# A change to a kernel

A Trainium2 kernel in Tile. Each change is traced through the code before it is run; then its result is given, and at the end why.

## The inputs

From the reference program:

~~~python
D_MODEL = 2048
BATCH = 1
SEQ = 256
DEPTH = 4
GRID_W = 64
CTX_LEN = 256
N_MIXERS = 3
D_BRANCH = D_MODEL
NORM_EPS = 1e-6
FOURIER_GROUPS = 8
HEAD_DIM = 64
N_HEADS = D_BRANCH // HEAD_DIM
N_KV_HEADS = 4
GQA_GROUP = N_HEADS // N_KV_HEADS
WINDOW = 128
BLOCK = 128
BAND = 3 * BLOCK
ROPE_BASE = 10000.0
ATTN_SCALE = HEAD_DIM ** -0.5
NEG_INF = -1e30
ATTN_IN = (N_HEADS + 2 * N_KV_HEADS) * HEAD_DIM + D_BRANCH
CONV_WIDTH = 31
N_FOURIER_LAYERS = (DEPTH + 2) // 3
N_ATTN_LAYERS = (DEPTH + 1) // 3
N_CONV_LAYERS = DEPTH // 3
kernel_name = 'hybrid_fourier_window_conformer_dit'
_drawn_inputs = setup_inputs
def setup_inputs(seed: int = 0) -> dict:
    key = jax.random.key(seed)
    ks = jax.random.split(key, 20)
    f32 = jnp.float32
    def nrm(k, shape, s):
        return jax.random.normal(k, shape, f32) * s
    d, e = D_MODEL, D_BRANCH
    return {
        'x': nrm(ks[0], (BATCH, SEQ, d), 1.0),
        'c': nrm(ks[1], (BATCH, d), 1.0),
        'ctx': nrm(ks[2], (BATCH, CTX_LEN, d), 1.0),
        'c_ctx': nrm(ks[3], (d,), 1.0),
        'norm_g': 1.0 + nrm(ks[4], (DEPTH, d), 0.05),
        'ada_w': nrm(ks[5], (DEPTH, d, 3 * d), 0.5 * d ** -0.5),
        'ada_b': nrm(ks[6], (DEPTH, 3 * d), 0.02),
        'four_w_in': nrm(ks[7], (N_FOURIER_LAYERS, d, 2 * e), d ** -0.5),
        'four_w_out': nrm(ks[8], (N_FOURIER_LAYERS, e, d), e ** -0.5),
        'attn_w_in': nrm(ks[9], (N_ATTN_LAYERS, d, ATTN_IN), d ** -0.5),
        'attn_sink': nrm(ks[10], (N_ATTN_LAYERS, N_HEADS), 0.5),
        'attn_w_out': nrm(ks[11], (N_ATTN_LAYERS, e, d), e ** -0.5),
        'conv_w_in': nrm(ks[12], (N_CONV_LAYERS, d, 3 * e), d ** -0.5),
        'conv_dw_w': nrm(ks[13], (N_CONV_LAYERS, CONV_WIDTH, e), CONV_WIDTH ** -0.5),
        'conv_dw_b': nrm(ks[14], (N_CONV_LAYERS, e), 0.02),
        'conv_ln_g': 1.0 + nrm(ks[15], (N_CONV_LAYERS, e), 0.05),
        'conv_ln_b': nrm(ks[16], (N_CONV_LAYERS, e), 0.02),
        'conv_w_out': nrm(ks[17], (N_CONV_LAYERS, e, d), e ** -0.5),
        'final_g': 1.0 + nrm(ks[18], (d,), 0.05),
    }
def setup_inputs(seed=0):
    import zlib
    import numpy as np
    out = dict(_drawn_inputs(seed))
    spreads = {}
    factors = {'ctx': 4.026,
     'norm_g': 3.09,
     'ada_b': 2.86,
     'attn_sink': 64.0,
     'conv_dw_b': 8.0,
     'conv_ln_g': 7.604,
     'conv_ln_b': 25.312}
    for name, (base, spread) in spreads.items():
        noise = np.random.default_rng([zlib.crc32(name.encode()), seed]).standard_normal(out[name].shape)
        drawn = base * np.exp(spread * noise) if base else spread * noise
        out[name] = __import__('jax').numpy.asarray(drawn.astype(out[name].dtype))
    for name, factor in factors.items():
        out[name] = (out[name] * factor).astype(out[name].dtype)
    return out
~~~

## The kernel

This version passes the check below. Parts that the changes do not touch are left out, as marked.

~~~python
import math
from contextlib import ExitStack
import numpy as np
import concourse.bass as bass
import concourse.tile as tile
from concourse import mybir
from concourse.masks import make_identity
from concourse._compat import with_exitstack
F32 = mybir.dt.float32
F32R = mybir.dt.float32r
BF16 = mybir.dt.bfloat16
AF = mybir.ActivationFunctionType
ALU = mybir.AluOpType
AX = mybir.AxisListType
PSUM = bass.MemoryType.PSUM
P = 128
D = 2048
KT = D // P
EPS = 1e-6
TAPS = 31
# ... lines 21 to 30 stand in the diff
SV = 26
SV1 = 28
SV2 = 22
LASTK = 1
WI = 5
OWN = 1
BS = 3
BS3 = 0
JZ = 8
A0Z = 2
PB1 = 0
# ... lines 42 to 49 stand in the diff
RP = 300
RP2 = 0
FH = 300
FJ = 3
FK = 0
NS1 = 2
TZ = 3
AWB = 4
RB = 4
# ... lines 59 to 64 stand in the diff
               conv_dw_b, conv_ln_g, conv_ln_b, conv_w_out, final_g, dft, rope, maskc, out):
    nc = tc.nc
    mm = nc.tensor.matmul
    cp = ctx.enter_context(tc.tile_pool(name="cp", bufs=1))
    wp = ctx.enter_context(tc.tile_pool(name="wp", bufs=1))
    ps_rs = ctx.enter_context(tc.tile_pool(name="ps_rs", bufs=1, space=PSUM))
    def rs_bank(n="rsb"):
        return ps_rs.tile([P, 512], F32, tag="rs", name=nm(n))
    def pool(st, name, space=None):
        kw = {} if space is None else {"space": space}
        return st.enter_context(tc.tile_pool(name=name, bufs=1, reuse_waits="tile", **kw))
    uid = [0]
    def nm(s):
        uid[0] += 1
        return f"{s}_{uid[0]}"
    def tmp(shape=(P, 512), dt=F32):
        return wp.tile(list(shape), dt, tag="tmp", bufs=TB, name=nm("tmp"))
    ident = cp.tile([P, P], F32, name="ident")
    make_identity(nc, ident)
    ones = cp.tile([P, P], F32, name="ones")
    nc.vector.memset(ones[:], 1.0)
    eps_t = cp.tile([P, 1], F32, name="eps_t")
    nc.vector.memset(eps_t[:], EPS)
    sel = cp.tile([P, 2], F32, name="sel")
    for o in range(2):
        nc.vector.tensor_reduce(sel[:, o:o + 1], ident[:, o:o + 97:32], axis=AX.X, op=ALU.add)
    sel8 = cp.tile([P, 8], F32, name="sel8")
    nc.vector.tensor_copy(sel8[:].rearrange("p (g o) -> p g o", g=4),
                          ident[:].rearrange("p (g r) -> p g r", g=4)[:, :, 0:2])
    one0 = cp.tile([P, 32], F32, name="one0")
    nc.gpsimd.memset(one0[:], 0.0)
    nc.gpsimd.memset(one0[:, 0:1], 1.0)
    csil = cp.tile([P, KT, 2], F32, name="csil")
    csil0 = cp.tile([P, 4, 32], F32, tag="csil0", name="csil0")
    nc.gpsimd.memset(csil0[:], 0.0)
    adabT = cp.tile([P, 192], F32, name="adabT")
    ngT = cp.tile([P, 64], F32, name="ngT")
    colT = cp.tile([P, 64], F32, name="colT")
    modc = [cp.tile([P, 48, 2 if l < 2 else 1], F32, name=f"modc{l}") for l in range(4)]
    def rows_T(dst, srcs, q=nc.scalar):
        n = sum(s.shape[0] for s in srcs)
        t = tmp((P, P))
        o = 0
        for s in srcs:
            q.dma_start(t[o:o + s.shape[0], :], s)
            o += s.shape[0]
        pt = rs_bank("rt")
        nc.tensor.transpose(pt[:, :n], t[:n, :], ident[:n, :n])
        if dst is not None:
            nc.vector.tensor_copy(dst, pt[:, :n])
        return pt
    def w_rows(w, k0, c0, n=2):
        return w[k0 * P:(k0 + n) * P, c0:c0 + 512].rearrange("(k p) c -> p k c", p=P)
    def w_pairs(w, g, c0):
        return w[g * 256:(g + 1) * 256, c0:c0 + 512].rearrange("(p e) c -> p e c", e=2)
    wbox = [None, None, 0, None, 0]
    every = [0, 0]
    def w_piece(src, deint=False, lo_eng=None, n=2, prio=SPLIT_PRIO):
        pl, nb = wbox[0], 2
        if wbox[3] is not None:
            wbox[4] += 1
            if wbox[4] % 3 == 1:
                pl, nb = wbox[3], 1
        raw = pl.tile([P, 2, 512], F32, tag="raw", bufs=nb, name=nm("raw"))
        if isinstance(src, list):
            for b, v in enumerate(src):
                nc.sync.dma_start(raw[:, :, b * 256:(b + 1) * 256], v)
        else:
            nc.sync.dma_start(raw[:, 0:n, :], src)
        pl, nb = wbox[0], 2
        if wbox[1] is not None:
            wbox[2] += 1
            if wbox[2] % 3 == 1:
                pl, nb = wbox[1], 1
        hi = pl.tile([P, 2, 512], F32R, tag="whi", bufs=nb, name=nm("whi"))
        lo = pl.tile([P, 2, 512], F32R, tag="wlo", bufs=nb, name=nm("wlo"))
        if deint:
            iv = raw[:, 0:n, :].rearrange("p k (g i e) -> p (k g) i e", g=2, e=2)
            hv = hi[:, 0:n, :].rearrange("p k (g e i) -> p (k g) i e", g=2, e=2)
            lv = lo[:, 0:n, :].rearrange("p k (g e i) -> p (k g) i e", g=2, e=2)
        else:
            iv, hv, lv = raw[:], hi[:], lo[:]
        eng = lo_eng or nc.vector
        if every[0] and lo_eng is None:
            every[1] += 1
            if every[1] % every[0] == 0:
                eng = nc.gpsimd
        with tc.high_priority(offset=prio):
            parts = n if eng is nc.vector else 1
            h = iv.shape[1] // parts
            for a in range(parts):
                c = slice(a * h, (a + 1) * h)
                nc.scalar.copy(hv[:, c], iv[:, c])
                eng.tensor_sub(lv[:, c], iv[:, c], hv[:, c].bitcast(F32))
        return hi, lo
    def gemm_T(outs, piece, rhs, kts, pump=None, span=(0, KT), n=2):
        for i, kt in enumerate(kts):
            whi, wlo = piece(kt)
            for ci, (o, first) in enumerate(outs):
                for k in range(n):
                    hh, hl = rhs(kt + k)
                    a, b = whi[:, k, ci * P:(ci + 1) * P], wlo[:, k, ci * P:(ci + 1) * P]
                    st = first and kt + k == span[0]
                    mm(o, a, hh, start=st, stop=False, skip_group_check=True)
                    mm(o, a, hl, start=False, stop=False, skip_group_check=True)
                    mm(o, b, hh, start=False, stop=kt + k == span[1] - 1, skip_group_check=True)
            if pump:
                pump()
    def outs4(banks):
        return [(b[:], True) for b in banks]
    def outs2(banks):
        return [(b[:, 256 * h:256 * h + 256], h == 0) for b in banks for h in range(2)]
    def gemm_N(accs, piece, lhs, kts, pump=None):
        for i, kt in enumerate(kts):
            whi, wlo = piece(kt)
            for m, acc in enumerate(accs):
                for k in range(2):
                    hh, hl = lhs(kt + k, m)
                    st = kt + k == 0
                    mm(acc[:], hh, whi[:, k, :], start=st, stop=False)
                    mm(acc[:], hh, wlo[:, k, :], start=False, stop=False)
                    mm(acc[:], hl, whi[:, k, :], start=False, stop=kt + k == KT - 1)
            if pump:
                pump()
    def ada_tiles(k, n, j, pl, pa):
        w = 2 * P * n
        for q in range(4):
            if j == 0 and q > 1:
                aw = wp.tile([P, D // 2], F32, tag="aw", bufs=AWB, name=nm("aw"))[:].rearrange("p (k c) -> p k c", k=4)
            else:
                aw = pl.tile([P, 4, 512], F32, tag="aw", bufs=2, name=nm("aw"))
            for i in range(2):
                c0 = (1 - i) * D + P * k
                nc.sync.dma_start(aw[:, :, i * P * n:(i + 1) * P * n],
                                  ada_w[0, q * 512:(q + 1) * 512, c0:c0 + P * n].rearrange("(k p) c -> p k c", p=P))
            for g in range(4):
                cs = csil[:, 4 * q + g, :] if q else csil0[:, g, :]
                mm(pa[32 * g:32 * g + cs.shape[-1], :w], cs, aw[:, g, :w],
# ... lines 203 to 205 left out
        with tc.high_priority(offset=FH if j < FJ else 0):
            a = tmp()
            nc.scalar.copy(a[:, :w], pa[:, :w])
            for i in range(2 * n):
                mm(pa[:, 2 * i:2 * i + 2], a[:, i * P:(i + 1) * P], sel[:], start=True, stop=True)
            for i, c0 in enumerate((16 + k, k)):
                dst = modc[0][:, c0:c0 + n, :]
                nc.vector.tensor_add(dst, pa[:, 2 * n * i:2 * n * (i + 1)].rearrange("p (k o) -> p k o", o=2),
                                     adabT[:, c0:c0 + n].unsqueeze(2).to_broadcast([P, n, 2]))
                if i == 0:
                    nc.vector.scalar_tensor_tensor(dst, dst, 1.0, ngT[:, k:k + n].unsqueeze(2).to_broadcast([P, n, 2]),
                                                   op0=ALU.add, op1=ALU.mult)
        yield
    def ada_group(l, s, st):
        pa = acc = None
        for kt in range(KT):
            aw = st.get(l, s, kt)
            if st.pe:
                fp = pa is None
# ... lines 225 to 232 stand in the diff
            else:
                cc = csil[:, kt, 0:1]
                fd = acc is None
                if fd:
                    acc = cp.tile([P, D], F32, tag="adacc", name=nm("adacc"))
                w = D // 2
                for i in range(2):
                    cs = slice(w * i, w * i + w)
                    if fd:
                        ins = nc.vector.tensor_scalar(acc[:, cs], aw[i][:], cc, None, op0=ALU.mult)
                    else:
                        ins = nc.vector.scalar_tensor_tensor(acc[:, cs], aw[i][:], cc, acc[:, cs],
                                                             op0=ALU.mult, op1=ALU.add)
                    if ada_v.behind is not None:
                        tc.add_manual_dep(ins.ins, ada_v.behind.ins.name,
                                          mybir.DependencyInfo(mybir.DependencyClass.NoSync, mybir.DependencyReason.DATA),
                                          reason="the start of a layer goes first")
                        ada_v.behind = None
            yield
        no = 2 if acc is None else 1
        if acc is not None:
            fp = pa is None
            if fp:
                pa = rs_bank("pa")
            for g in range(4):
                mm(pa[32 * g:32 * g + 32, :], one0[:], acc[:, 512 * g:512 * g + 512],
                   start=fp, stop=True, skip_group_check=True)
        a = tmp()
        nc.scalar.copy(a[:], pa[:])
        for j in range(4):
            mm(pa[:, 8 * j:8 * j + 8], a[:, j * P:(j + 1) * P], sel8[:], start=True, stop=True, skip_group_check=True)
        no = min(no, 2 if l < 2 else 1)
        dst = modc[l][:, 16 * s:16 * s + 16, 0:no]
        c0 = 48 * l + 16 * s
        for o in range(no):
            dv = modc[l][:, 16 * s:16 * s + 16, o].rearrange("p (g j) -> p g j", g=4)
            nc.vector.tensor_add(dv, pa[:, :32].rearrange("p (j g o) -> p g j o", g=4, o=2)[:, :, :, o],
                                 adabT[:, c0:c0 + 16].rearrange("p (g j) -> p g j", g=4))
        if s == 1:
            g = ngT[:, 16 * l:16 * l + 16].unsqueeze(2).to_broadcast([P, 16, no])
            nc.vector.scalar_tensor_tensor(dst, dst, 1.0, g, op0=ALU.add, op1=ALU.mult)
        yield
    psa_box = [None]
    class Stream:
# ... lines 277 to 280 left out
        def get(self, l, s, kt):
            aw = []
            for h in range(2):
                t = wp.tile([P, D // 2], F32, tag="aw", bufs=AWB, name=nm("aw"))
                c0 = s * D + h * (D // 2)
                nc.sync.dma_start(t[:], ada_w[l, kt * P:(kt + 1) * P, c0:c0 + D // 2])
# ... lines 287 to 291 left out
        def pump(self, k):
# ... lines 293 to 303 left out
        def plan(self, quarters, steps):
            self.rate = max(0.0, (4 * quarters - self.done) / steps)
            self.goal = 4 * quarters
        def step(self):
            if self.done < self.goal:
                self.pump(self.rate)
            elif self.open:
                self.close()
        def until(self, l, s):
            need = KT * (self.todo.index((l, s)) + 1)
            self.credit = 0.0
            self.pump(max(0, need - self.done))
            if self.done == need:
                self.close()
    ada_a = Stream(True, [(0, 2), (1, 0), (1, 1)])
    ada_v = Stream(False, [(1, 2)] + [(l, s) for l in (2, 3) for s in range(3)])
    def shift(l, kt, o):
        return modc[l][:, kt, o:o + 1]
    def scale(l, kt, o):
# ... lines 323 to 329 stand in the diff
        dg = tmp()
        nc.vector.tensor_scalar(dg[:, :P], ident[:], r[:, 0:1], None, op0=ALU.mult)
# ... lines 332 to 337 stand in the diff
        nc.scalar.copy(rs[:], pt[:, :256])
        return rs
    class Stats:
        def __init__(self, tag="ss", eng=None, late=False):
# ... lines 342 to 349 stand in the diff
            elif self.k:
                self.eng.tensor_add(self.ss[:], self.ss[:], dst[:, :256])
            self.k += 1
            if self.late:
                return
            if self.k == KT - LASTK:
                self.pt = rs_bank("pss")
                self.col(self.ss)
            elif self.k > KT - LASTK:
                self.col(dst)
        def flush(self):
            self.pt = rs_bank("pss")
            for i, t in enumerate([self.ss] + self.last):
                self.col(t, i == 0, i == len(self.last))
        def col(self, t, first=None, stop=None):
            first = self.k == KT - LASTK if first is None else first
            stop = self.k == KT if stop is None else stop
            for m in range(2):
                mm(self.pt[:, m:m + 1], t[:, m * P:(m + 1) * P], ones[:, 0:1],
# ... lines 369 to 376 stand in the diff
    built = [None]
    def build_h(xt, rs, l, kt, o, hh, hl):
        t = tmp()
        n = xt.shape[-1]
        nc.vector.scalar_tensor_tensor(t[:, :n], xt, scale(l, kt, o), rs, op0=ALU.mult, op1=ALU.mult)
        nc.scalar.activation(hh, t[:, :n], AF.Identity, bias=shift(l, kt, o), scale=1.0)
        built[0] = nc.vector.scalar_tensor_tensor(hl, t[:, :n], shift(l, kt, o), hh.bitcast(F32),
# ... lines 384 to 391 stand in the diff
            self.l, self.rs, self.done = l, None, 0
            t = cp.tile([P, 128], F32, tag="csil0", name=nm("sh"))
            self.sh, self.col = t[:, 0:2 * KT].rearrange("p (k r) -> p k r", r=2), t[:, 64:68]
            sv = modc[l][:, 0:16, 0]
# ... lines 396 to 402 stand in the diff
            nc.scalar.copy(hx[kt][:, :, 256:WX], self.sh[:, kt, :].unsqueeze(2).to_broadcast([P, 2, WX - 256]))
        def rhs(self, kt):
            return hx[kt][:, 0, :], hx[kt][:, 1, :]
        def norm(self, st):
            with tc.high_priority(offset=CH):
                st.flush()
                r = wp.tile([P, 4], F32, tag="rcol", bufs=2, name=nm("rcol"))
                nc.scalar.activation(r[:, :2], st.cols()[:, 0:2], AF.Sqrt, bias=eps_t[:], scale=1.0 / D)
                nc.vector.reciprocal(r[:, :2], r[:, :2])
                dg = tmp()
                nc.scalar.mul(dg[:, :P], ident[:], r[:, 0:1])
                nc.scalar.mul(dg[:, P:2 * P], ident[:], r[:, 1:2])
            yield
            with tc.high_priority(offset=CH):
                self.prs = rs_bank("prs")
                mm(self.prs[:, :256], ones[:], dg[:, :256], start=True, stop=True)
                self.rs = cp.tile([P, 256], F32, tag="ss", name=nm("rstd"))
                nc.scalar.copy(self.rs[:], self.prs[:, :256])
# ... lines 421 to 427 stand in the diff
            nc.scalar.copy(col, bank[:, 256:257])
            t = tmp()
            nc.vector.tensor_mul(t[:, :256], bank[:, 0:256], self.rs[:])
            nc.scalar.activation(dst, t[:, :256], func, bias=col, scale=1.0)
    def boundary(st, l, hold=False):
        def build(kt, rs):
            build_h(xT[kt][:], rs, l, kt, 0, *new_hx(kt))
        def first(prs):
            build(0, prs)
            build(1, prs)
        with tc.high_priority(offset=CH):
            rs = st.rstd(first)
            for kt in range(2, HPK):
                build(kt, rs[:])
        ada_v.behind = built[0]
        if hold:
            yield
        for kt in range(HPK, KT):
            build(kt, rs[:])
    def split(hh, hl, src):
        nc.scalar.copy(hh, src)
        nc.vector.tensor_sub(hl, src, hh.bitcast(F32))
    xT = [cp.tile([P, 256], F32, name=f"xT{k}") for k in range(KT)]
    def load_dft(pl):
        raw = tmp()
        raw2 = tmp()
# ... lines 454 to 459 left out
    def fourier_u(accs, tabs, wk, psd, ys, w, dtag):
# ... lines 461 to 464 left out
        for t, b in zip(u2, accs[2:]):
            nc.scalar.copy(t[:], b[:])
        for s in range(w // 256):
            if s:
                us = split_r(u2)
            bs = [psd.tile([P, 512], F32, tag=dtag, bufs=2, name=nm("pb")) for _ in range(2)]
            for g in range(2):
                yield
                for p in range(2):
                    cs = slice(g * 256 + p * P, g * 256 + p * P + P)
                    o = bs[p][:, 256 * g:256 * g + 256]
                    for m, (uh, ul) in enumerate(us):
                        mm(o, uh[:, cs], tm[0][m], start=m == 0, stop=False)
                        mm(o, uh[:, cs], tm[1][m], start=False, stop=False)
                        mm(o, ul[:, cs], tm[0][m], start=False, stop=m == 1)
            t2 = tmp()
            nc.scalar.copy(t2[:], bs[1][:])
            b = [tmp(), tmp()]
            for t, op in zip(b, (ALU.add, ALU.subtract)):
                with tc.high_priority(offset=RP2):
# ... lines 485 to 488 left out
            for e, (bh, bl) in enumerate(bsp):
# ... lines 490 to 492 left out
                for q, ks in enumerate((slice(0, 258), slice(258, 512))):
                    tq = slice(e * 256 + q * P, e * 256 + q * P + P)
                    mm(pm[:, ks], th[:, tq], bh[:, ks], start=True, stop=False)
                    mm(pm[:, ks], th[:, tq], bl[:, ks], start=False, stop=False)
# ... lines 497 to 533 left out
    hxp = ctx.enter_context(tc.tile_pool(name="hxp", bufs=1, reuse_waits="tile"))
# ... lines 535 to 545 left out
    psD = pool(l0, "psD0", PSUM)
    psa_box[0] = pool(l0, "psada0", PSUM)
# ... lines 548 to 554 left out
        return ada_tiles(*steps[j], j, aw0, psa_box[0].tile([P, 512], F32, tag="ada", name=nm("pa")))
# ... lines 556 to 564 left out
    def to_channels(s, w):
        for i, t in enumerate(nat[s]):
# ... lines 567 to 573 left out
            if m:
                for kk in range(w // 256):
                    pt = psA.tile([P, 512], F32, tag="acc", bufs=4, name=nm("pxt"))
# ... lines 577 to 588 left out
        with tc.high_priority(offset=CH):
# ... lines 590 to 600 left out
    rs = [to_channels(0, 1024), None]
    wi = four_w_in[0]
# ... lines 603 to 605 left out
    h0 = [(hxp.tile([P, 512], F32R, tag=f"hx{k}", name=nm("hh")),
           hp.tile([P, 512], F32R, tag=f"hl{k}", name=nm("hl"))) for k in range(KT)]
# ... lines 608 to 613 left out
        for kt in range(steps[j][0], sum(steps[j])):
# ... lines 615 to 618 left out
    for o in range(2):
        if o:
            rs[1] = to_channels(1, 512)
        cs = slice(256 * o, 256 * o + 256)
        with tc.high_priority(offset=CH):
            h_start(0, (o,))
        for cg in range(4):
            if cg % 2:
                next(nxt)
            banks = [psA.tile([P, 512], F32, tag="acc", bufs=4, name=nm("accz")) for _ in range(2)]
            for ci, (oo, first) in enumerate(outs2(banks)):
                hh, hl = (t[:, cs] for t in h0[0])
# ... lines 631 to 648 left out
        for cg in range(4):
# ... lines 650 to 653 left out
            accs = [psA.tile([P, 512], F32, tag="acc", bufs=4, name=nm("accz")) for _ in range(4)]
# ... lines 655 to 672 left out
    wk = pool(l0, "wk0")
    tabs = load_dft(wk)
    rbox[0] = wk
    yh = [None] * KT
    def split_y0(kt):
        yh[kt] = (hxp.tile([P, 512], F32R, tag=f"hx{kt}", name=nm("yh")),
# ... lines 679 to 688 left out
    for cg in range(4):
        accs = [psA.tile([P, 512], F32, tag="acc", bufs=4, name=nm("accu")) for _ in range(4)]
# ... lines 691 to 708 left out
    st, stc = Stats(), Stats("ssc")
    def res0(accs, cg, o):
        for ci in range(4):
            kt = 4 * cg + ci
            dst, sc = (cTk(kt), stc) if o else (xT[kt][:], st)
# ... lines 714 to 716 left out
    for cg in range(4):
        accs = [psA.tile([P, 512], F32, tag="acc", bufs=4, name=nm("acco")) for _ in range(4)]
        def piece(kt):
# ... lines 720 to 723 left out
        if cg == 3:
            sqrt_table(st.ss[:, 0:1])
            tail = {kt: piece(kt) for kt in range(KT - 4, KT, 2)}
            for o in range(2):
                cs = slice(256 * o, 256 * o + 256)
# ... lines 729 to 738 left out
    for _ in bnd:
# ... lines 740 to 743 left out
    wk = pool(l1, "wk1")
# ... lines 745 to 773 left out
    wi = attn_w_in[0]
    at = ExitStack()
# ... lines 776 to 778 left out
    pump1 = ada_v.step
# ... lines 780 to 782 left out
        return psA.tile([P, 512], F32, tag="acc", bufs=3, name=nm(n))
# ... lines 784 to 791 left out
    def do_q(g):
        accs = [accA("accq") for _ in range(2)]
# ... lines 794 to 803 left out
        for i in range(4):
            pt = psT("pqt")
# ... lines 806 to 814 left out
    def do_kv():
        for kt in range(KT):
            build_h(cTk(kt), rsc[:], 1, kt, 1, hc[kt // 2][:, 0, kt % 2, :], hc[kt // 2][:, 1, kt % 2, :])
        pt = psT("sinkp")
        mm(pt[:, :32], ones[0:1, :], sk1[:], start=True, stop=True)
        nc.vector.tensor_scalar(nsink[:], pt[:, :32], -1.0, None, op0=ALU.mult)
        accs = [accA("acckv"), psSS("acckv"), psSS("acckv"), psS.tile([P, 512], F32, tag="o", name="acckv")]
        gemm_N(accs, lambda kt: w_piece(w_rows(wi, kt, D)), lhs1, range(0, KT, 2))
        for m in range(4):
# ... lines 824 to 835 left out
            for hl, dst in ((0, kTh), (1, kTl)):
                pt = psT("pkt")
# ... lines 838 to 843 left out
    on = [None] * 16
    npt = [0]
    def do_attn(g, qT):
# ... lines 847 to 850 left out
        for i in range(4):
            pTs = []
            for h in (2 * i, 2 * i + 1):
# ... lines 854 to 856 left out
                for m in range(2):
# ... lines 858 to 868 left out
                    pt = psT("ppt")
# ... lines 870 to 880 left out
            for m in range(2):
# ... lines 882 to 888 left out
                nc.tensor.transpose(po[:, 256 + m * P:256 + (m + 1) * P], eb[:].rearrange("p h d -> p (h d)"),
                                    ident[:])
            rb = wk.tile([P, 256], F32, tag="rb", bufs=2, name=nm("rb"))
            nc.scalar.copy(rb[:], po[:, 256:])
            j = 4 * g + i
            if j % 2 == 0:
                on[j // 2] = pc_.tile([P, 2, 256], F32, tag=f"cT{j // 2}", name=nm("on"))
# ... lines 896 to 902 left out
    yh = [None] * 8
    def rhsx(kt):
        return hx[kt][:, 0, 0:256], hx[kt][:, 1, 0:256]
    for g in range(4):
        accs = [accA("accz") for _ in range(2)]
        gemm_T(outs2(accs), lambda kt: w_piece(w_rows(wi, kt, 2560 + g * 512)), rhsx, range(0, KT, 2), pump1)
        for i in range(2):
            sz = tmp()
# ... lines 911 to 915 left out
            yh[2 * g + i] = t
# ... lines 917 to 919 left out
    psa_box[0] = pool(xs, "psada2", PSUM)
    def acc2(s, n=2):
        return [psA.tile([P, 512], F32, tag="acc", bufs=4, name=nm(s)) for _ in range(n)]
    def out_proj(l, piece, rhs, pmp, after, nxt=None):
        st = Stats(late=nxt is not None)
        dfr = None
        for cg in range(4):
            pm = pmp
            if cg == 3 and nxt:
                dfr = nxt()
                todo = iter(range(12))
                def pm():
                    pmp()
                    for kt in [k for k in (next(todo, None), next(todo, None)) if k is not None]:
                        dfr.start(kt)
                outs = outs2(acc2("acco"))
            elif cg == 3:
                sqrt_table(st.ss[:, 0:1])
                bk = acc2("acco", 3)
                outs = [(bk[0][:, :256], True), (bk[0][:, 256:], False), (bk[1][:, :256], True), (bk[2][:, :256], True)]
            else:
                outs = outs2(acc2("acco"))
            gemm_T(outs, lambda kt: piece(kt, cg), rhs, range(0, KT, 2), pm)
            for ci in range(4):
                kt = 4 * cg + ci
                nc.vector.scalar_tensor_tensor(xT[kt][:], outs[ci][0], gate(l, kt, 0), xT[kt][:],
                                               op0=ALU.mult, op1=ALU.add)
                if cg == 3 and nxt:
                    dfr.start(kt)
                st.add(xT[kt][:])
# ... lines 950 to 976 stand in the diff
    l2 = ExitStack()
    hp = pool(l2, "h2")
    wk = pool(l2, "wk2")
    psD = pool(l2, "psD2", PSUM)
    wi = conv_w_in[0]
    NP = 256 + 2 * PAD
    gp = [wk.tile([P, NP], F32, tag=f"gp{i}", name=f"gp{i}") for i in range(4)]
    for t in gp:
        nc.gpsimd.memset(t[:], 0.0)
# ... lines 986 to 1030 stand in the diff
            nc.gpsimd.tensor_mul(gt[:, PAD:PAD + 256], sa[:, 256 * ci:256 * ci + 256], sg[:, 256 * ci:256 * ci + 256])
            pv = psD.tile([P, 512], F32, tag="cv", bufs=2, name=nm("pv"))
            if T0A:
                nc.scalar.activation(pv[:, :256], gt[:, 0:256], AF.Identity, bias=colT[:, kt:kt + 1],
                                     scale=dwT[:, kt, 0:1])
            else:
                nc.vector.tensor_scalar(pv[:, :256], gt[:, 0:256], dwT[:, kt, 0:1], colT[:, kt:kt + 1],
                                    op0=ALU.mult, op1=ALU.add)
            for t in range(1, TAPS):
                nc.vector.scalar_tensor_tensor(pv[:, :256], gt[:, t:t + 256], dwT[:, kt, t:t + 1], pv[:, :256],
                                               op0=ALU.mult, op1=ALU.add)
            nc.scalar.copy(cv[kt][:], pv[:, :256])
            if kt == 0:
                nc.vector.tensor_copy(csum[:], pv[:, :256])
            elif CSP > kt:
                nc.gpsimd.tensor_add(csum[:], cv[kt][:], csum[:])
            else:
                nc.vector.tensor_add(csum[:], pv[:, :256], csum[:])
    def ln_part():
        for _ in range(LNW):
# ... lines 1051 to 1077 stand in the diff
        between.step()
        pump2()
# ... lines 1080 to 1086 stand in the diff
            nc.scalar.activation(zt[:], accs[i][:], AF.Silu)
            zall += [zt[:, :256], zt[:, 256:]]
        if cg == LNP:
            between.put(ln_part())
    between.finish()
    ada_v.plan(T2O, SV2)
    def nxt3():
        ada_v.until(3, 1)
        ada_v.plan(T3S, 8)
        return Deferred(3)
    st, dfr = out_proj(2, lambda kt, cg: w_piece(w_rows(conv_w_out[0], kt, cg * 512)),
                       lambda kt: (yh[kt][:, 0, :], yh[kt][:, 1, :]), pump2, None, nxt3)
    l2.close()
    l3 = ExitStack()
    hp = pool(l3, "h3")
    wk = pool(l3, "wk3")
    psD = pool(l3, "psD3", PSUM)
    tabs = load_dft(wk)
    wi = four_w_in[1]
    ys = [hp.tile([P, 2, 256], F32, tag=f"y{g}", name=f"y3_{g}") for g in range(8)]
    yh = [hp.tile([P, 2, 256], F32R, tag=f"yh{k}", name=f"yh3_{k}") for k in range(KT)]
    ada_v.plan(28, 60)
    rbox[0] = wk
    def pump5():
# ... lines 1111 to 1114 left out
        ada_v.step()
    def pump5u():
        ada_v.step()
        dfr.build(2)
    def split_y3(cg):
        between.finish()
        for kt in range(4 * cg, 4 * cg + 4):
            split(yh[kt][:, 0, :], yh[kt][:, 1, :], ys[kt // 2][:, kt % 2, :])
    for cg in range(4):
        def piece_z(kt):
            return w_piece(w_rows(wi, kt, D + cg * 512), deint=True)
        if cg:
            accs = acc2("accz")
            gemm_T(outs2(accs), piece_z, rhsx, range(0, KT, 2), pump5)
# ... lines 1129 to 1131 left out
        else:
            banks = acc2("accz") + [psD.tile([P, 512], F32, tag="cv", bufs=2, name=nm("accz")) for _ in range(2)]
            first_chunk(dfr, st, banks, piece_z, pump5)
            for i, b in enumerate(banks):
                dfr.leave(ys[i // 2][:, i % 2, :], b, AF.Silu, i)
        accs = acc2("accu")
        gemm_N(accs, lambda kt: w_piece(w_rows(wi, kt, cg * 512)),
               lambda kt, m: (hx[kt][:, 0, m * P:(m + 1) * P], hx[kt][:, 1, m * P:(m + 1) * P]),
               range(0, KT, 2), pump5u if cg == 0 else ada_v.step)
        between.put(fourier_u(accs, tabs, wk, psD, ys[2 * cg:2 * cg + 2], 256, "cv"))
    ada_v.until(3, 2)
# ... lines 1143 to 1148 left out
    onat = [[wk.tile([P, 512], F32, name=f"on{m}_{q}") for q in range(4)] for m in range(2)]
    xg = {}
    def fin(kt):
        t = wk.tile([P, 256], F32, tag="xg", bufs=5, name=nm("xg"))
        nc.scalar.mul(t[:], xT[kt][:], colT[:, 48 + kt:49 + kt])
        xg[kt] = t
        if kt % 4 == 3:
            for m in range(2):
                pt = psD.tile([P, 512], F32, tag="cv", bufs=2, name=nm("pfin"))
# ... lines 1158 to 1160 left out
    st = out_proj(3, lambda kt, cg: w_piece(w_pairs(four_w_out[1], kt // 2, cg * 512)),
# ... lines 1162 to 1172 left out
def _dft():
# ... lines 1174 to 1176 left out
    cs = [(np.cos(w * n * (2 * s + e)), np.sin(w * n * (2 * s + e))) for e in range(2)]
# ... lines 1178 to 1221 left out
~~~

## The check

Each version is built for the chip and then run in the instruction-level simulator with its race detector on. The run must end, and the outputs must be finite and agree with the reference within bounds. A version can fail by a data race, a semaphore race, a deadlock, NaN or inf, wrong values, a read of memory that it has not written, or a refusal by the build. The simulator fills memory that was never written with NaN and refuses most reads of bytes that still belong to an earlier tile. Tile gives a tile its slot at its first write; tiles of one tag take their slots in the order in which the code first writes them, while other ready work may be reordered; a deadlock over slots is found when the kernel is built.

## Change 1, to the kernel above

~~~diff
--- before.py
+++ after.py
@@ -21,10 +21,12 @@
 PAD = TAPS // 2
 SPLIT_PRIO = 300
 A0U = 7.5
-T0U = 8.5
-T0O = 12
-T1 = 18
-T1O = 22
+T0U = 6.5
+T0O = 9
+T1 = 14.25
+T1O = 18.25
+T2 = 21
+T2Z = 21
 T2O = 24
 T3S = 24.5
 SA = 22
@@ -42,8 +44,6 @@
 PB1O = 0
 PB2 = 0
 CSP = 15
-LSP = 0
-MSP = 0
 T0A = 1
 LNW = 4
 EV3 = 2
@@ -59,6 +59,7 @@
 TB = 3
 CH = 300
 HPK = 6
+NORM = 3, 4
 @with_exitstack
 def dit_kernel(ctx: ExitStack, tc: tile.TileContext, x, c, ctxt, c_ctx, norm_g, ada_w, ada_b,
                four_w_in, four_w_out, attn_w_in, attn_sink, attn_w_out, conv_w_in, conv_dw_w,
@@ -225,8 +226,12 @@
                 if fp:
                     pa = psa_box[0].tile([P, 512], F32, tag="ada", name=nm("pa"))
                 cs = csil[:, kt, :]
-                if fp:
+                if fp and kt < 4:
                     cs = csil0[:, kt, :]
+                elif fp:
+                    cs = cp.tile([P, 128], F32, tag="csil0", name="cpad")[:, :32]
+                    nc.vector.memset(cs, 0.0)
+                    nc.vector.tensor_copy(cs[:, 0:2], csil[:, kt, :])
                 for g in range(4):
                     mm(pa[32 * g:32 * g + cs.shape[-1], :], cs, aw[g // 2][:, 512 * (g % 2):512 * (g % 2) + 512],
                        start=fp, stop=kt == KT - 1, skip_group_check=True)
@@ -323,7 +328,7 @@
         return modc[l][:, 16 + kt, o:o + 1]
     def gate(l, kt, o):
         return modc[l][:, 32 + kt, o:o + 1]
-    def rstd_bc(sc, tag="ss", first=None):
+    def rstd_bc(sc, tag="ss", first=None, keep=False):
         r = wp.tile([P, 4], F32, tag="rcol", bufs=2, name=nm("rcol"))
         nc.scalar.activation(r[:, :2], sc, AF.Sqrt, bias=eps_t[:], scale=1.0 / D)
         nc.vector.reciprocal(r[:, :2], r[:, :2])
@@ -332,6 +337,8 @@
         nc.scalar.mul(dg[:, P:2 * P], ident[:], r[:, 1:2])
         pt = rs_bank("prs")
         mm(pt[:, :256], ones[:], dg[:, :256], start=True, stop=True)
+        if keep:
+            return pt[:, :256]
         if first:
             first(pt[:, :256])
         rs = cp.tile([P, 256], F32, tag=tag, name=nm("rstd"))
@@ -342,8 +349,10 @@
             self.k, self.tag, self.eng, self.late = 0, tag, eng or nc.vector, late
             self.ss = cp.tile([P, 256], F32, tag=tag, name=nm("ss"))
             self.last = []
-        def add(self, src):
-            dst = self.ss if self.k == 0 else tmp()
+        def add(self, src, out=None):
+            if self.k == 0 or self.k >= KT - LASTK:
+                out = None
+            dst = self.ss if self.k == 0 else tmp() if out is None else out
             nc.scalar.square(dst[:, :256], src)
             if self.k >= KT - LASTK:
                 self.last.append(dst)
@@ -369,8 +378,8 @@
                    start=first and m == 0, stop=stop, skip_group_check=True)
         def cols(self):
             return self.pt
-        def rstd(self, first=None):
-            return rstd_bc(self.cols()[:, 0:2], self.tag, first)
+        def rstd(self, first=None, keep=False):
+            return rstd_bc(self.cols()[:, 0:2], self.tag, first, keep)
     def sqrt_table(s):
         t = wp.tile([P, 4], F32, tag="rcol", bufs=2, name=nm("warm"))
         nc.scalar.activation(t[:, 0:1], s, AF.Sqrt)
@@ -384,8 +393,8 @@
                                                   op0=ALU.add, op1=ALU.subtract)
     hx = [None] * KT
     WX = 258
-    def new_hx(kt):
-        hx[kt] = hxp.tile([P, 2, WX], F32R, tag=f"hx{kt}", name=nm("hx"))
+    def new_hx(kt, w=256):
+        hx[kt] = hxp.tile([P, 2, w], F32R, tag=f"hx{kt}", name=nm("hx"))
         return hx[kt][:, 0, 0:256], hx[kt][:, 1, 0:256]
     class Deferred:
         def __init__(self, l):
@@ -396,7 +405,7 @@
             nc.scalar.copy(self.sh[:, :, 0].bitcast(F32R), sv)
             nc.vector.tensor_sub(self.sh[:, :, 1], sv, self.sh[:, :, 0])
         def start(self, kt):
-            hh, hl = new_hx(kt)
+            hh, hl = new_hx(kt, WX)
             nc.scalar.activation(hh, xT[kt][:], AF.Identity, scale=scale(self.l, kt, 0))
             nc.vector.scalar_tensor_tensor(hl, xT[kt][:], scale(self.l, kt, 0), hh.bitcast(F32),
                                            op0=ALU.mult, op1=ALU.subtract)
@@ -421,7 +430,8 @@
             yield
         def build(self, n):
             for kt in range(self.done, min(KT, self.done + n)):
-                build_h(xT[kt][:], self.rs[:], self.l, kt, 0, hx[kt][:, 0, 0:256], hx[kt][:, 1, 0:256])
+                with tc.high_priority(offset=CH):
+                    build_h(xT[kt][:], self.rs[:], self.l, kt, 0, hx[kt][:, 0, 0:256], hx[kt][:, 1, 0:256])
             self.done = min(KT, self.done + n)
         def leave(self, dst, bank, func, i):
             col = self.col[:, i:i + 1]
@@ -950,27 +960,27 @@
                 if after:
                     after(kt)
         return (st, dfr) if nxt else st
-    def first_chunk(dfr, st, banks, piece, pump, third=None):
+    def first_chunk(dfr, st, banks, piece, pump):
         norm = dfr.norm(st)
         step = [0]
         def pm():
             pump()
             i = step[0]
             step[0] += 1
-            if i in (1, 2):
+            if i in NORM:
                 next(norm)
-            elif i == 3 and third:
-                third()
-            elif i > 3:
+            elif i > NORM[1]:
                 dfr.build(2)
         gemm_T([(b[:, 0:WX], True) for b in banks], piece, dfr.rhs, range(0, KT, 2), pm)
     ada_v.until(1, 2)
+    ada_v.plan(T1O, SV1)
+    if not PB1O:
+        every[0] = 0
+    st = out_proj(1, lambda kt, cg: w_piece(w_rows(attn_w_out[0], kt, cg * 512)),
+                  lambda kt: (yh[kt // 2][:, 0, kt % 2, :], yh[kt // 2][:, 1, kt % 2, :]), pump1, None)
     ada_v.until(2, 1)
-    ada_v.plan(T1O, SV1)
+    list(boundary(st, 2))
     every[0] = 0
-    st, dfr = out_proj(1, lambda kt, cg: w_piece(w_rows(attn_w_out[0], kt, cg * 512)),
-                       lambda kt: (yh[kt // 2][:, 0, kt % 2, :], yh[kt // 2][:, 1, kt % 2, :]), pump1, None,
-                       lambda: Deferred(2))
     l1.close()
     cst.close()
     wbox[1] = wbox[3] = pool(xs, "wB")
@@ -986,45 +996,34 @@
     cv = [wk.tile([P, 256], F32, tag=f"cv{k}", name=f"cv{k}") for k in range(KT)]
     csum = wk.tile([P, 256], F32, name="csum")
     dwT = wk.tile([P, KT, 32], F32, name="dwT")
-    dwr = [wk.tile([P, 512], F32, tag="zt", bufs=8, name=nm("dwr")) for _ in range(4)]
-    for i, t in enumerate(dwr):
-        nc.scalar.dma_start(t[:TAPS, :], conv_dw_w[0, :, i * 512:(i + 1) * 512])
     def load_dw():
-        pt = psa_box[0].tile([P, 512], F32, tag="ada", name="pdw")
         for i in range(4):
+            t = tmp((TAPS, 512))
+            nc.scalar.dma_start(t[:TAPS, :], conv_dw_w[0, :, i * 512:(i + 1) * 512])
+            pt = psD.tile([P, 512], F32, tag="cv", bufs=2, name=nm("pdw"))
             for k in range(4):
-                c0 = P * i + 32 * k
-                nc.tensor.transpose(pt[:, c0:c0 + TAPS], dwr[i][:TAPS, k * P:(k + 1) * P], ident[:TAPS, :TAPS])
-        nc.vector.tensor_copy(dwT[:, :, :TAPS], pt[:].rearrange("p (k t) -> p k t", t=32)[:, :, :TAPS])
+                nc.tensor.transpose(pt[:, k * 32:k * 32 + TAPS], t[:TAPS, k * P:(k + 1) * P], ident[:TAPS, :TAPS])
+            nc.vector.tensor_copy(dwT[:, 4 * i:4 * i + 4, :TAPS],
+                                  pt[:, :128].rearrange("p (k t) -> p k t", t=32)[:, :, :TAPS])
     cnt = [0]
     def lo_eng():
         cnt[0] += 1
         return nc.vector if cnt[0] <= PB2 else nc.gpsimd
+    ada_v.pe = True
+    ada_v.plan(T2, 64)
     pump2 = ada_v.step
-    ada_v.plan(T1O, 64)
     def piece_ga(kt, cg):
         return w_piece([wi[kt * P:(kt + 2) * P, c0:c0 + 256].rearrange("(k p) c -> p k c", p=P)
                         for c0 in (cg * 256, D + cg * 256)], lo_eng=lo_eng())
-    def pump2b():
-        pump2()
-        dfr.build(2)
     for cg in range(8):
-        if cg:
-            accs = acc2("accg")
-        else:
-            banks = acc2("accg") + [psD.tile([P, 512], F32, tag="cv", bufs=2, name=nm("accg")) for _ in range(2)]
+        accs = acc2("accg")
         sa = wk.tile([P, 512], F32, tag="sa", bufs=2, name=nm("sa"))
         sg = wk.tile([P, 512], F32, tag="sg", bufs=2, name=nm("sg"))
-        if cg:
-            gemm_T(outs2(accs), lambda kt: piece_ga(kt, cg), rhsx, range(0, KT, 2), pump2b if cg == 1 else pump2)
-            nc.scalar.copy(sa[:], accs[0][:])
-            nc.scalar.activation(sg[:], accs[1][:], AF.Sigmoid)
-        else:
-            first_chunk(dfr, st, banks, lambda kt: piece_ga(kt, 0), pump2, load_dw)
-            for i in range(2):
-                dfr.leave(sa[:, 256 * i:256 * i + 256], banks[i], AF.Identity, i)
-            for i in range(2):
-                dfr.leave(sg[:, 256 * i:256 * i + 256], banks[2 + i], AF.Sigmoid, 2 + i)
+        gemm_T(outs2(accs), lambda kt: piece_ga(kt, cg), rhsx, range(0, KT, 2), pump2)
+        if cg == 0:
+            load_dw()
+        nc.scalar.copy(sa[:], accs[0][:])
+        nc.scalar.activation(sg[:], accs[1][:], AF.Sigmoid)
         for ci in range(2):
             kt = 2 * cg + ci
             gt = gp[kt % 4]
@@ -1051,27 +1050,29 @@
             yield
         pmean = psD.tile([P, 512], F32, tag="cv", bufs=2, name="pmean")
         mm(pmean[:, :256], ones[:], csum[:], start=True, stop=True)
-        mean = wk.tile([P, 256], F32, name="mean")
-        nc.scalar.mul(mean[:], pmean[:, :256], 1.0 / D)
-        st2 = Stats(eng=nc.gpsimd if LSP else None)
+        nc.scalar.mul(pmean[:, :256], pmean[:, :256], 1.0 / D)
+        psq = psD.tile([P, 512], F32, tag="cv", bufs=2, name="psq")
+        st2 = Stats()
         yield
         for kt in range(KT):
-            (nc.gpsimd if kt < MSP else nc.vector).tensor_sub(cv[kt][:], cv[kt][:], mean[:])
-            st2.add(cv[kt][:])
+            nc.vector.tensor_sub(cv[kt][:], cv[kt][:], pmean[:, :256])
+            st2.add(cv[kt][:], psq[:, 256 * (kt % 2):256 * (kt % 2) + 256])
             if kt % 3 == 2:
                 yield
-        rs2 = st2.rstd()
+        rs2 = st2.rstd(keep=True)
         yield
         for kt in range(KT):
             while kt >= len(zall):
                 yield
-            nc.vector.tensor_mul(cv[kt][:], cv[kt][:], rs2[:])
+            nc.vector.tensor_mul(cv[kt][:], cv[kt][:], rs2)
             nc.scalar.activation(cv[kt][:], cv[kt][:], AF.Silu, bias=colT[:, 32 + kt:33 + kt],
                                  scale=colT[:, 16 + kt:17 + kt])
             nc.vector.tensor_mul(cv[kt][:], cv[kt][:], zall[kt])
             split(yh[kt][:, 0, :], yh[kt][:, 1, :], cv[kt][:])
             if kt % 2:
                 yield
+    ada_v.pe = False
+    ada_v.plan(T2Z, 32)
     yh = [hp.tile([P, 2, 256], F32R, tag=f"yh{k}", name=f"yh2_{k}") for k in range(KT)]
     zall = []
     def pump2z():
@@ -1080,7 +1081,7 @@
     LNP = 0
     for cg in range(4):
         accs = acc2("accz")
-        gemm_T(outs2(accs), lambda kt: w_piece(w_rows(wi, kt, 2 * D + cg * 512), lo_eng=lo_eng()), rhsx,
+        gemm_T(outs2(accs), lambda kt: w_piece(w_rows(wi, kt, 2 * D + cg * 512), lo_eng=nc.gpsimd if cg < 2 else None), rhsx,
                range(0, KT, 2), pump2z)
         for i in range(2):
             zt = wk.tile([P, 512], F32, tag="zt", bufs=8, name=nm("zt"))
~~~

### Trace

1. Hunk inventory.
- Constants: `T0U`, `T0O`, `T1 = 14.25`, `T1O = 18.25` altered; `T2 = 21`, `T2Z = 21`, `NORM = 3, 4` new; `LSP`, `MSP` removed.
- `ada_group`: a first PE step at `kt >= 4` takes a padded tile "cpad", `cp` pool, tag "csil0", [P,128] F32.
- `rstd_bc`, `Stats.rstd`: `keep` returns the "rs" bank itself. `Stats.add`: `out` may receive the square.
- `new_hx`: width 256 by default, `WX` for `Deferred.start`. `Deferred.build`: priority.
- `first_chunk`: norm steps at 3 and 4, no `third`.
- Layer 1 out-projection: no `Deferred(2)`; `boundary(st, 2)` instead.
- `load_dw`: `tmp` rows and "cv" banks. Layer 2 `cg` 0 joins the plain path. `ada_v.pe` True, then False.
- `ln_part`: mean and rstd stay in PSUM, squares in `psq`. z pieces: `lo_eng` changed.

2. Constants. Does a use of `LSP` or `MSP` remain? The printed uses, `nc.gpsimd if LSP` and `kt < MSP`, are both deleted. `T2` and `T2Z` are assigned before `dit_kernel`, and `PB1O = 0` is in the context lines. The names resolve as far as the lines are printed.

3. `ada_group` with `ada_v`: the counts. `todo` is (1,2), (2,0), (2,1), (2,2), (3,0), (3,1), (3,2), 16 steps each, so `done` 0-15 is (1,2), 64-79 is (3,0), 80-95 is (3,1), 96-111 is (3,2). `ada_v.plan(T1O, SV1)` sets `goal = 4 * 18.25 = 73`. `out_proj(1, ...)` makes 4 chunks of 8 pieces, 32 pump calls, against 28 planned steps. The rate stays below one for a start near 57 (`T1`), so `done` should stop at 73. `until(2, 1)` needs 48 and pumps 0. The body of `pump` is left out; the counter is taken as `step` and `until` use it.

4. The switch. At `done` 73 the open group is (3,0), next `kt` = 9. Steps 0-8 ran with `pe` False, so `acc` is set and `pa` is None. Then `ada_v.pe = True` and `ada_v.plan(T2, 64)`: goal 84, rate 11/64, over 8 chunks of 8 pumps.
- At `kt` 9, `fp` is true and `kt < 4` false, so `cs = cp.tile([P, 128], F32, tag="csil0", name="cpad")[:, :32]`, followed by `memset` and a copy of two columns. The matmuls write `pa` with 32 columns per group of partitions, so all 128 rows of `pa` are filled. Operands and partition bases 0, 32, 64, 96 agree.
- At the end of the group `acc` is added into the same `pa` with `fp` false. `one0` has 32 columns with only column 0 nonzero, so row 32g gains the DVE part. The numbers join properly.

5. Is the slot free for "cpad"? Pool `cp` has `bufs=1`, and `csil0 = cp.tile([P, 4, 32], F32, tag="csil0", name="csil0")` holds the tag's only slot. Formerly the next holder was `Deferred(2)`, and no PE group began after it, because `ada_v` always ran with `pe` False. Now the holder following `csil0` is "cpad". The question is whether `csil0` is read again after "cpad" has been requested.
- (3,0) ends at `done` 80. Goal 84 continues into (3,1) while `pe` is still True. The 64 steps at 11/64 put `done` past 80 after about 41 pumps, inside the eight chunks.
- The new generator has `pa = acc = None`. At `kt` = 0, `fp` is true, and `if fp and kt < 4: cs = csil0[:, kt, :]` reads `csil0[:, 0, :]`: the old tile, after "cpad" was created in the same slot.

6. What does that read do? The slot of `csil0` returns only after all its accessors, and the (3,1) `kt` 0 matmul is one of them. "cpad" gets its slot at its `memset`, which must therefore wait for that matmul.
- Could the scheduler move the matmul forward? Its output is `pa = psa_box[0].tile([P, 512], F32, tag="ada", ...)`, from `psa_box[0] = pool(xs, "psada2", PSUM)`, and `pool` sets `bufs=1`. The previous "ada" tile is the `pa` of (3,0), whose first write is the matmul on "cpad". Tiles of one tag are first written in code order, so the (3,1) bank cannot come first.
- The cycle: `memset` of "cpad" waits for release of `csil0`; that waits for the (3,1) matmul; that waits for the second "ada" tile; that waits for release of the first, whose accessors need "cpad". No order of ready work breaks it.

7. Does a printed line rebind `csil0` or refill it as a new tile? None does; the only other holder of the tag is `Deferred`'s "sh" tile, now only from `nxt3`, later still. Left-out lines are not guessed at. Could the numbers avoid `kt` 0 on PE? Only if `done` were 80 or more before the switch, or stayed below 81 until `ada_v.pe = False`; goals 73 and 84 exclude both.

8. `ada_v.pe = False` at `done` 84: (3,1) at `kt` 4 goes to `acc` with `fd` true, `pa` already open. The final `one0` matmuls then add to it. That combination is coherent. `ada_v.behind` is spent at the first DVE step, on an instruction later than the one it names.

9. `Stats.add` with `psq`. For `kt` 0 `out` is dropped and `ss` is written; for `kt` 15 a `tmp` is used; for 1-14 the halves alternate at 256 and 0. The DVE add reads one PSUM input, `dst[:, :256]`, with `ss` in SBUF, which the VectorE limit of one PSUM tensor input permits. The ACT square writes F32. `pmean` and `psq` fill both "cv" slots and `load_dw` is finished by then.

10. `keep=True`: `rs2` is the single "rs" bank, read through the last `tensor_mul`. Another "rs" request meanwhile would come from a DVE-only group closing, but `T2Z` holds the goal at 84 in the z chunks and `between.finish()` precedes `plan(T2O, SV2)`. The bank is not asked for in between.

11. `new_hx` and `first_chunk`. Layer 2 reads columns 0:256 through `rhsx`; `Deferred(3)` still gets 258 columns. Norm at calls 3 and 4, builds at 5, 6, 7 rewrite `hx` 0-5 after pieces 0-10 have used them; `pump5u` builds the rest. `load_dw` runs before the first `dwT` read.

12. Weighing. The one fault followed to its end is the read of `csil0` after its slot was asked for by "cpad", closed into a cycle by the one-bank "ada" tag. It depends on counts, not timing, and appears while slots are assigned. A stale read is no alternative form: the slot is waited for. The forecast is a deadlock over slots found at the build.

Verdict before the run: it deadlocks (chance of passing: 8 in 100).

### Result

The version deadlocked.

~~~text
DeadlockException: Deadlock detected!
Tile cpad_11474 (needed by I-11475, InstMemset from kernel.py::233) is waiting for a slot of tag 'csil0' of pool 'cp' (bufs=1); all of that tag's slots are held by csil0_82.
Tile aw_2103_12045 (needed by I-12046, InstDMACopy from kernel.py::291) is waiting for a slot of tag 'aw' of pool 'wp' (bufs=4); all of that tag's slots are held by aw_2042_11469, aw_2043_11471, aw_2077_11775, aw_2078_11777.
Tile whi_2427_15292 (needed by I-15294, InstTensorCopy from kernel.py::158) is waiting for a slot of tag 'whi' of pool 'wB' (bufs=1); all of that tag's slots are held by whi_2415_15189.
Tile raw_2442_15430 (needed by I-15431, InstDMACopy from kernel.py::134) is waiting for a slot of tag 'raw' of pool 'wB' (bufs=1); all of that tag's slots are held by raw_2431_15328.
Tile whi_2432_15330 (needed by I-15332, InstTensorCopy from kernel.py::158) is waiting for a slot of tag 'whi' of pool 'wA' (bufs=2); all of that tag's slots are held by whi_2418_15221, whi_2424_15260.
Tile raw_2439_15398 (needed by I-15399, InstDMACopy from kernel.py::134) is waiting for a slot of tag 'raw' of pool 'wA' (bufs=2); all of that tag's slots are held by raw_2426_15290, raw_2434_15360.
If the tiles on a line above must be live at the same time, raise bufs= for their tag or give some of them another tag.
  line 1218, in kernel: with tile.TileContext(nc) as tc:
~~~

## Trying a fix

Steps 5 and 6 found it: the message's `cpad_11474`, wanted by memset I-11475, waits for `csil0_82`, which (3,1) at `kt` 0 still reads. While "cpad" shares the one slot of tag "csil0", layer 3's first PE steps must not read `csil0` after "cpad" is requested; sending them all through "cpad" costs no new slot.

~~~diff
--- before.py
+++ after.py
@@ -227,8 +227,8 @@
                     pa = psa_box[0].tile([P, 512], F32, tag="ada", name=nm("pa"))
                 cs = csil[:, kt, :]
-                if fp and kt < 4:
+                if fp and l < 2 and kt < 4:
                     cs = csil0[:, kt, :]
                 elif fp:
-                    cs = cp.tile([P, 128], F32, tag="csil0", name="cpad")[:, :32]
+                    cs = cp.tile([P, 128], F32, tag="csil0", name=nm("cpad"))[:, :32]
                     nc.vector.memset(cs, 0.0)
                     nc.vector.tensor_copy(cs[:, 0:2], csil[:, kt, :])
~~~

`csil0` is then read only by the groups of `ada_a`, all before the first "cpad". The second "cpad", for (3,1), waits only for the (3,0) matmuls at `kt` 9, and "sh" of `Deferred(3)` follows both. No space is added. The remaining risk is a fault the deadlock hid, in the PSUM-held `psq`, `pmean` and `rs2` or the mixed PE and DVE sums; the trace found those sound, so a pass is expected. Chance of passing: 84 in 100.

The patched version passed the check.

The run confirms that the patch breaks the cycle and that the trace's other hunks hold together in the simulator; the patched version was not run on a chip, and no hunk was tested alone. The patch cures the fault and gives up only one more `memset` and copy. A separate tag for "cpad" should also break the cycle. The forecast's "read only by the groups of `ada_a`" is false: `ada_tiles` reads `csil0[:, g, :]` too. "All before the first "cpad"" rests partly on left-out lines.

## Why change 1 failed

The deciding rule is the message's: a tile waits until its tag's slot is released, and release follows every reader of the earlier tile. The message does not name the reader; the code supplies it, since the goal keeps the next group's first step on the PE. Before the change `ada_v` stayed on the vector path, so no read of `csil0` followed the request for "sh".

On a chip. The build stops while the instructions are being ordered, so no program exists and nothing reaches a chip.

The trace in hindsight. The forecast was right. Steps 5 and 6 decided it. The counts 73, 84 and 11/64 recompute. Step 5's "past 80 after about 41 pumps" is one step early: at 11/64, 41 pumps give seven steps and bring `done` to 80, and the eighth step, (3,1) `kt` 0, comes at about pump 47, still inside the 64.

Step 7 is false in one bound: "Only if `done` were 80 or more before the switch". At exactly 80 the next step is (3,1) `kt` 0, still on the PE; 81 is needed to avoid that step, although at 80 no "cpad" would be requested before it.

Step 6 closes the cycle through the "ada" bank; the message prints no "ada" line and shows `aw` exhausted instead, so that link is not confirmed. By their numbers the four `aw` tiles that hold the slots belong to the (3,0) steps at `kt` 9 and 10, whose matmuls wait for "cpad"; the `aw` tiles of (3,1) come later in the same tag, which closes the cycle as well. Step 3 rested on the left-out body of `pump`; the message agrees with its outcome but prints no count. The trace named no second fault. The patched version keeps the PSUM `psq` and `keep` accesses of steps 9 and 10, which settles those for the simulator.

To carry over. When a new tile joins a tag whose slots are all held by earlier tiles, a setup constant for example, follow the code past the new request and check whether anything later still reads the tile whose slot it needs, above all when a mode flag such as `pe` brings back a path that had ended.
